# Differential-attention software pipeline: one more stage between exponentials and weight transposes, with a third probability buffer

A Trainium2 kernel in raw Bass, reviewed for correctness before it was run.

## The reference

~~~python
import math
import jax, jax.numpy as jnp
from jax import lax
import numpy as np
D_MODEL = 1024
BATCH = 1
SEQ = 256
DEPTH = 1
DEC_BATCH = 1
DEC_SEQ = 512
PAST_LEN = 128
GLA_HEADS = 4
GLA_DK = 64
GLA_DV = 128
GLA_GATE_RANK = 16
GLA_TAU = 16.0
GLA_CHUNK = 64
DIFF_HEADS = 4
DIFF_DH = 64
DIFF_DV = 2 * DIFF_DH
Q_BLOCK = 128
ROPE_THETA = 10000.0
N_EXPERTS = 16
EC_FACTOR = 2
D_EXPERT = 2 * D_MODEL
RMS_EPS = 1e-6
GLA_QK = GLA_HEADS * GLA_DK
GLA_V = GLA_HEADS * GLA_DV
DIFF_QK = DIFF_HEADS * 2 * DIFF_DH
DIFF_V = DIFF_HEADS * DIFF_DV
MIX_WIDTH = GLA_V + DIFF_V
IN_SIZES = (GLA_QK, GLA_QK, GLA_V, GLA_V, GLA_GATE_RANK, GLA_GATE_RANK, DIFF_QK, DIFF_QK, DIFF_V)
IN_WIDTH = sum(IN_SIZES)
kernel_name = "hymba_gla_diffattn_ec_moe_encoder"
def rms_norm(x, gain):
    xf = x.astype(jnp.float32)
    y = xf * lax.rsqrt(jnp.mean(xf * xf, axis=-1, keepdims=True) + RMS_EPS)
    return y * gain.astype(jnp.float32)
def lambda_init(layer):
    return 0.8 - 0.6 * math.exp(-0.3 * layer)
def apply_rope(x):
    T, dh = x.shape[1], x.shape[-1]
    inv_freq = jnp.power(ROPE_THETA, -jnp.arange(0, dh, 2, dtype=jnp.float32) / dh)
    ang = jnp.arange(T, dtype=jnp.float32)[:, None] * inv_freq[None, :]
    cos = jnp.cos(ang)[None, :, None, None, :]
    sin = jnp.sin(ang)[None, :, None, None, :]
    x1, x2 = x[..., : dh // 2], x[..., dh // 2:]
    return jnp.concatenate([x1 * cos - x2 * sin, x2 * cos + x1 * sin], axis=-1)
def gla_chunked(q, k, v, log_a, strict):
    B, T, H, DK = q.shape
    DV = v.shape[-1]
    C = GLA_CHUNK
    N = T // C
    def blk(t):
        return t.reshape(B, N, C, H, t.shape[-1]).transpose(0, 3, 1, 2, 4).astype(jnp.float32)
    q, k, v, log_a = blk(q), blk(k), blk(v), blk(log_a)
    b = jnp.cumsum(log_a, axis=3)
    b_mid = b[:, :, :, C // 2 - 1: C // 2, :]
    b_last = b[:, :, :, C - 1: C, :]
    scores = jnp.einsum('bhncd,bhnsd->bhncs', q * jnp.exp(b - b_mid), k * jnp.exp(b_mid - b))
    idx = jnp.arange(C)
    mask = (idx[:, None] > idx[None, :]) if strict else (idx[:, None] >= idx[None, :])
    scores = jnp.where(mask, scores, 0.0)
    o_intra = jnp.einsum('bhncs,bhnse->bhnce', scores, v)
    u = jnp.einsum('bhncd,bhnce->nbhde', k * jnp.exp(b_last - b), v)
    decay = jnp.exp(b_last[:, :, :, 0, :]).transpose(2, 0, 1, 3)
    def step(s, inp):
        d, du = inp
        return d[..., None] * s + du, s
    s0 = jnp.zeros((B, H, DK, DV), jnp.float32)
    _, s_prev = lax.scan(step, s0, (decay, u))
    o_inter = jnp.einsum('bhncd,nbhde->bhnce', q * jnp.exp(b), s_prev)
    o = o_intra + o_inter
    return o.transpose(0, 2, 3, 1, 4).reshape(B, T, H, DV)
def gla_mixer(q, k, v, og, lr_f, lr_b, wg_f, bg_f, wg_b, bg_b, norm_g):
    B, T, _ = q.shape
    q = q.reshape(B, T, GLA_HEADS, GLA_DK).astype(jnp.float32) * (GLA_DK ** -0.5)
    k = k.reshape(B, T, GLA_HEADS, GLA_DK)
    v = v.reshape(B, T, GLA_HEADS, GLA_DV)
    z_f = (lr_f @ wg_f).astype(jnp.float32) + bg_f.astype(jnp.float32)
    z_b = (lr_b @ wg_b).astype(jnp.float32) + bg_b.astype(jnp.float32)
    la_f = (jax.nn.log_sigmoid(z_f) / GLA_TAU).reshape(B, T, GLA_HEADS, GLA_DK)
    la_b = (jax.nn.log_sigmoid(z_b) / GLA_TAU).reshape(B, T, GLA_HEADS, GLA_DK)
    o_f = gla_chunked(q, k, v, la_f, False)
    fl = lambda t: jnp.flip(t, axis=1)
    o_b = fl(gla_chunked(fl(q), fl(k), fl(v), fl(la_b), True))
    o = rms_norm(o_f + o_b, norm_g).reshape(B, T, GLA_V)
    return o * jax.nn.silu(og.astype(jnp.float32))
def diff_attention(q, k, v, qn_g, kn_g, lq1, lk1, lq2, lk2, norm_g, lam_init):
    B, T, _ = q.shape
    q = q.reshape(B, T, DIFF_HEADS, 2, DIFF_DH)
    k = k.reshape(B, T, DIFF_HEADS, 2, DIFF_DH)
    v = v.reshape(B, T, DIFF_HEADS, DIFF_DV).astype(jnp.float32)
    q = apply_rope(rms_norm(q, qn_g)) * (DIFF_DH ** -0.5)
    k = apply_rope(rms_norm(k, kn_g))
    f32 = jnp.float32
    lam = (jnp.exp(jnp.sum(lq1.astype(f32) * lk1.astype(f32)))
           - jnp.exp(jnp.sum(lq2.astype(f32) * lk2.astype(f32))) + lam_init)
    nb = T // Q_BLOCK
    qb = q.reshape(B, nb, Q_BLOCK, DIFF_HEADS, 2, DIFF_DH).transpose(1, 0, 2, 3, 4, 5)
    def block(qblk):
        s = jnp.einsum('bqhmd,bkhmd->bhmqk', qblk, k)
        p = jax.nn.softmax(s, axis=-1)
        w = p[:, :, 0] - lam * p[:, :, 1]
        return jnp.einsum('bhqk,bkhe->bqhe', w, v)
    o = lax.map(block, qb)
    o = o.transpose(1, 0, 2, 3, 4).reshape(B, T, DIFF_HEADS, DIFF_DV)
    o = rms_norm(o, norm_g) * (1.0 - lam_init)
    return o.reshape(B, T, DIFF_V)
def expert_choice_ffn(h, w_router, w_gate, w_up, w_down):
    B, T, D = h.shape
    n = B * T
    cap = max(1, EC_FACTOR * n // N_EXPERTS)
    xt = h.reshape(n, D)
    aff = jax.nn.softmax((xt @ w_router).astype(jnp.float32), axis=-1)
    gates, idx = lax.top_k(aff.T, cap)
    xe = xt[idx]
    a = jnp.einsum('ecd,edf->ecf', xe, w_gate)
    u = jnp.einsum('ecd,edf->ecf', xe, w_up)
    ye = jnp.einsum('ecf,efd->ecd', jax.nn.silu(a) * u, w_down).astype(jnp.float32)
    ye = ye * gates[..., None]
    out = jnp.zeros((n, D), jnp.float32).at[idx.reshape(-1)].add(ye.reshape(-1, D))
    return out.reshape(B, T, D)
def encoder_layer(x, layer, norm1_g, w_in, gla_wg_f, gla_bg_f, gla_wg_b, gla_bg_b, gla_norm_g,
                  qk_norm_q, qk_norm_k, lambda_q1, lambda_k1, lambda_q2, lambda_k2, diff_norm_g,
                  w_out, norm2_g, w_router, w_gate, w_up, w_down):
    dt = x.dtype
    h = rms_norm(x, norm1_g).astype(dt)
    proj = h @ w_in
    offs = [int(o) for o in np.cumsum(IN_SIZES)[:-1]]
    gq, gk, gv, gog, glr_f, glr_b, dq, dk, dv = jnp.split(proj, offs, axis=-1)
    a = gla_mixer(gq, gk, gv, gog, glr_f, glr_b, gla_wg_f, gla_bg_f, gla_wg_b, gla_bg_b, gla_norm_g)
    d = diff_attention(dq, dk, dv, qk_norm_q, qk_norm_k, lambda_q1, lambda_k1, lambda_q2,
                       lambda_k2, diff_norm_g, lambda_init(layer))
    mix = jnp.concatenate([a, d], axis=-1).astype(dt)
    x = x + (mix @ w_out).astype(dt)
    h2 = rms_norm(x, norm2_g).astype(dt)
    x = x + expert_choice_ffn(h2, w_router, w_gate, w_up, w_down).astype(dt)
    return x
def setup_inputs(seed: int = 0) -> dict:
    key = jax.random.key(seed)
    ks = jax.random.split(key, 24)
    f32 = jnp.float32
    nrm = lambda k, shape, scale: jax.random.normal(k, shape, f32) * scale
    gain = lambda k, n: 1.0 + 0.01 * jax.random.normal(k, (DEPTH, n), f32)
    return {
        "x_prompt": jax.random.normal(ks[0], (BATCH, SEQ, D_MODEL), f32),
        "x_sample": jax.random.normal(ks[1], (DEC_BATCH, DEC_SEQ, D_MODEL), f32),
        "norm1_g": gain(ks[2], D_MODEL),
        "w_in": nrm(ks[3], (DEPTH, D_MODEL, IN_WIDTH), D_MODEL ** -0.5),
        "gla_wg_f": nrm(ks[4], (DEPTH, GLA_GATE_RANK, GLA_QK), GLA_GATE_RANK ** -0.5),
        "gla_bg_f": nrm(ks[5], (DEPTH, GLA_QK), 0.1),
        "gla_wg_b": nrm(ks[6], (DEPTH, GLA_GATE_RANK, GLA_QK), GLA_GATE_RANK ** -0.5),
        "gla_bg_b": nrm(ks[7], (DEPTH, GLA_QK), 0.1),
        "gla_norm_g": gain(ks[8], GLA_DV),
        "qk_norm_q": gain(ks[9], DIFF_DH),
        "qk_norm_k": gain(ks[10], DIFF_DH),
        "lambda_q1": nrm(ks[11], (DEPTH, DIFF_DH), 0.1),
        "lambda_k1": nrm(ks[12], (DEPTH, DIFF_DH), 0.1),
        "lambda_q2": nrm(ks[13], (DEPTH, DIFF_DH), 0.1),
        "lambda_k2": nrm(ks[14], (DEPTH, DIFF_DH), 0.1),
        "diff_norm_g": gain(ks[15], DIFF_DV),
        "w_out": nrm(ks[16], (DEPTH, MIX_WIDTH, D_MODEL), MIX_WIDTH ** -0.5),
        "norm2_g": gain(ks[17], D_MODEL),
        "w_router": nrm(ks[18], (DEPTH, D_MODEL, N_EXPERTS), D_MODEL ** -0.5),
        "w_gate": nrm(ks[19], (DEPTH, N_EXPERTS, D_MODEL, D_EXPERT), D_MODEL ** -0.5),
        "w_up": nrm(ks[20], (DEPTH, N_EXPERTS, D_MODEL, D_EXPERT), D_MODEL ** -0.5),
        "w_down": nrm(ks[21], (DEPTH, N_EXPERTS, D_EXPERT, D_MODEL), D_EXPERT ** -0.5),
    }
def reference(x_prompt, x_sample, norm1_g, w_in, gla_wg_f, gla_bg_f, gla_wg_b, gla_bg_b,
              gla_norm_g, qk_norm_q, qk_norm_k, lambda_q1, lambda_k1, lambda_q2, lambda_k2,
              diff_norm_g, w_out, norm2_g, w_router, w_gate, w_up, w_down):
    y_prompt = x_prompt
    y_sample = x_sample
    for l in range(DEPTH):
        lw = (norm1_g[l], w_in[l], gla_wg_f[l], gla_bg_f[l], gla_wg_b[l], gla_bg_b[l],
              gla_norm_g[l], qk_norm_q[l], qk_norm_k[l], lambda_q1[l], lambda_k1[l],
              lambda_q2[l], lambda_k2[l], diff_norm_g[l], w_out[l], norm2_g[l],
              w_router[l], w_gate[l], w_up[l], w_down[l])
        y_prompt = encoder_layer(y_prompt, l, *lw)
        y_sample = encoder_layer(y_sample, l, *lw)
    return (y_prompt, y_sample)
_drawn_inputs = setup_inputs
def setup_inputs(seed=0):
    import zlib
    import numpy as np
    out = dict(_drawn_inputs(seed))
    spreads = {}
    factors = {'norm1_g': 3.751,
     'gla_bg_f': 3.957,
     'gla_bg_b': 3.818,
     'gla_norm_g': 28.106,
     'qk_norm_q': 5.307,
     'qk_norm_k': 6.133,
     'lambda_k2': 2.758,
     'diff_norm_g': 97.638,
     'norm2_g': 17.052}
    for name, (base, spread) in spreads.items():
        noise = np.random.default_rng([zlib.crc32(name.encode()), seed]).standard_normal(out[name].shape)
        drawn = base * np.exp(spread * noise) if base else spread * noise
        out[name] = __import__('jax').numpy.asarray(drawn.astype(out[name].dtype))
    for name, factor in factors.items():
        out[name] = (out[name] * factor).astype(out[name].dtype)
    return out
~~~

## The kernel before

This version passed the check below.

Parts that the change does not touch are left out, as marked.

~~~python
from contextlib import ExitStack
import numpy as np
import concourse.bass as bass
from concourse import mybir
from concourse.alu_op_type import AluOpType as ALU
ACT = mybir.ActivationFunctionType
F32 = mybir.dt.float32
F32R = mybir.dt.float32r
U32 = mybir.dt.uint32
AX_X = mybir.AxisListType.X
P = 128
D = 1024
KD = D // P
T_PROMPT, T_SAMPLE = 256, 512
TOK = T_PROMPT + T_SAMPLE
NT = TOK // P
GROUPS = ((0, 2), (2, 4))
HEADS = 4
DK, DV = 64, 128
RANK = 16
CHUNK = 64
NCH = TOK // CHUNK
SL = 512
C_QK, C_V, C_OG, C_LR = 0, 512, 1024, 1536
C_DQ, C_DK, C_DV = 1568, 2080, 2592
SLICES = (C_QK, C_DQ, C_DK, C_V, C_DV, C_OG)
EPS = 1e-6
TAU = 16.0
LAM_INIT = 0.2
NE = 16
FE = 2 * D
CAP_P, CAP_S = 2 * T_PROMPT // NE, 2 * T_SAMPLE // NE
CAP = CAP_P + CAP_S
NPAIR = NE // 2
FS = 512
NS = FE // FS
FC = FS // P
RAW = 8
CONV = 4
AHEAD = 3
TW = 2048
def tile_plan():
# ... lines 43 to 49 left out
    for n, u in enumerate(body):
        plan.append(u)
        if u == ("tok", 4, NT - 1):
            plan += [("gate", 0, 0), ("gate", 0, 1)]
        if n >= lag and n - lag < 2 * NT:
            v = n - lag
            plan.append(("rope", v // NT, v % NT))
# ... lines 57 to 77 left out
def build(nc, a, y_prompt, y_sample, h2_dram):
    ctx = ExitStack()
    with ctx:
        def sb(name, shape, dt=F32):
            return ctx.enter_context(nc.sbuf_tensor(name, shape, dt))
        def sem(name):
            return ctx.enter_context(nc.semaphore(name))
        ps = ctx.enter_context(nc.psum_tensor("ps", [P, 8, 512], F32))
# ... lines 86 to 94 left out
        X = at("X", 131072, [P, NT, D])
        HT = at("HT", 155648, [P, KD, TOK])
# ... lines 97 to 116 left out
        XE = at("XE", 180224, [P, D])
# ... lines 118 to 137 left out
        W = [ring[:, s, :].rearrange("p (k n) -> p k n", k=KD) for s in range(2)]
        o = 2 * 4096
        Q = part(o, 3072).rearrange("p (h t) -> p h t", h=HEADS); o += 3072
        K = part(o, 3072).rearrange("p (h t) -> p h t", h=HEADS); o += 3072
        V = part(o, 3072).rearrange("p (t n) -> p t n", t=NT); o += 3072
        VD = part(o, 3072).rearrange("p (t n) -> p t n", t=NT); o += 3072
        OG = part(o, 3072).rearrange("p (t n) -> p t n", t=NT); o += 3072
        QT = part(o, 3072).rearrange("p (h t) -> p h t", h=HEADS); o += 3072
        KT = part(o, 3072).rearrange("p (h t) -> p h t", h=HEADS); o += 3072
        OA = part(o, 3072).rearrange("p (t n) -> p t n", t=NT); o += 3072
        assert o == 8 * 4096
        OD = K.rearrange("p h t -> p (h t)").rearrange("p (t n) -> p t n", t=NT)
# ... lines 150 to 154 left out
        t2 = [part(0, SL, hnf), part(SL, SL, hnf)]
        gains = OG[:, 0, 0:256].rearrange("p (m d) -> p m d", m=4)
        lamv = OG[:, 0, 256:512].rearrange("p (m d) -> p m d", m=4)
        tabf = tabs[:].rearrange("p a b c -> p (a b c)")
        htf = HT[:].rearrange("p k t -> p (k t)")
        zT1, zT2, cum = (part(4096 + n * TOK, TOK) for n in range(3))
        qtil = [part(4096 + 3 * TOK, TOK), part(0, TOK, htf)]
        ktil = [part(4096 + 4 * TOK, TOK), part(TOK, TOK, htf)]
        qhat = [part(0, TOK, tabf), part(2 * TOK, TOK, htf)]
        khat = [part(2 * D - TOK, TOK, hnf), part(3 * TOK, TOK, htf)]
        khT = [part(0, TOK).rearrange("p (t c) -> p t c", t=NT),
               part(4 * TOK, TOK, htf).rearrange("p (t c) -> p t c", t=NT)]
        states = [part(TOK, NCH * DV).rearrange("p (n e) -> p n e", n=NCH),
                  part(5 * TOK, NCH * DV, htf).rearrange("p (n e) -> p n e", n=NCH)]
        Ssb = [part(0, TOK, hnf).rearrange("p (t c) -> p t c", t=NT),
               part(7 * TOK, TOK, htf).rearrange("p (t c) -> p t c", t=NT)]
        bmid = part(TOK, NCH, hnf)
        blast = part(TOK + NCH, NCH, hnf)
        decay = [part(TOK + (2 + n) * NCH, NCH, hnf) for n in range(2)]
        qf = Q.rearrange("p h t -> p (h t)")
        prob = [part(0, 1024, qf).rearrange("p (m n) -> p m n", m=2),
                part(1024, 1024, qf).rearrange("p (m n) -> p m n", m=2)]
        wmix = [part(2048, 512, qf), part(2560, 512, qf)]
        wT = [part(1024, 512, hnf).rearrange("p (t c) -> p t c", t=4),
              part(1536, 512, hnf).rearrange("p (t c) -> p t c", t=4)]
        square = [part(0, SL, hnf), part(SL, SL, hnf)]
        h2T = [part(n * D, D, qf).rearrange("p (k c) -> p k c", k=KD) for n in range(2)]
        junk = part(2 * D, D, qf)
        junk1 = ring[:, 6, 0:1024]
        iota = scanm[:]
        aff = lrT[0:NE, :]
        topv = part(0, CAP, tabf)[0:NE]
        topf = part(CAP, CAP, tabf)[0:NE]
        topi = part(2 * CAP, CAP, tabf)[0:NE].bitcast(U32)
        gidx = part(3 * CAP, NE + 1, tabf).bitcast(U32)
        grow = part(3 * CAP + 24, NE, tabf)
        gate = part(3 * CAP + 48, NE, tabf)
        def slice_raw(n, k):
            if n % 2 == 0:
                return W[1][:, k, :]
            if k < 6:
                return (OA if n == len(SLICES) - 1 else OG)[:, k, :]
            return gnorm[:, (k - 6) * SL:(k - 5) * SL]
        def slice_low(n, k):
            if n % 2 == 0:
                return wil[:, k, :]
            if k < 6:
                return (wil_oa if n == len(SLICES) - 1 else wil_og)[:, k, :]
            return wil_gn[:, k - 6, :]
        def wout_high(f, k):
# ... lines 205 to 228 left out
        s_kt, s_ktc, s_sc, s_pred, s_u, s_st, s_o, s_oc = (sem(n) for n in
            ("keys_turned", "keys_copied", "gla_scores", "gla_masked", "state_updates", "states_done",
             "gla_out", "gla_out_copied"))
        s_s, s_mx, s_p, s_w, s_wt, s_wtc, s_pv, s_pvc = (sem(n) for n in
            ("scores", "row_max", "exps", "weights_mixed", "weights_turned", "weights_copied", "attn_out",
             "attn_out_copied"))
        s_c, s_cm = sem("mix_factor"), sem("second_map_scaled")
        s_ego, s_vare, s_rte, s_mix = sem("exp_gate"), sem("variance_heads"), sem("root_heads"), sem("mixed")
        s_mt, s_mta, s_mtd, s_op, s_x1 = (sem(n) for n in
# ... lines 238 to 255 left out
        UNITS = tile_plan()
        NCONST = 20
# ... lines 258 to 267 left out
        LR_COPIED = sum(evacuated_by(k[0]) == "act" for k in UNITS[:UNITS.index(("lr", 0, 1)) + 1])
        NEXT_SLICE = {slice_end(n - 1): n for n in range(1, len(SLICES))}
        n_free_a = sum(evacuated_by(k[0]) == "act" for k in UNITS)
        n_free_d = sum(evacuated_by(k[0]) == "dve" for k in UNITS)
        TILES = weight_plan()
        NTI = len(TILES)
        assert NTI % RAW == 0 and NTI % CONV == 0
        place = {t: n for n, t in enumerate(TILES)}
        def tile_used(i, kind, q):
            return s_used, NTI * i + (place[kind, q, 1] + 1)
        ATT = [(g, h, t) for g in range(2) for t in range(GROUPS[g][1]) for h in range(HEADS)]
        block = ctx.enter_context(nc.Block())
        @block.sync
        def _(sp):
# ... lines 282 to 285 left out
            def load_slice(n):
# ... lines 287 to 291 left out
                else:
                    sp.dma_start((OA if n == len(SLICES) - 1 else OG), src[:, 0:6, :]).then_inc(s_win[1], 16)
                    sp.dma_start(gnorm[:].rearrange("p (k n) -> p k n", k=2), src[:, 6:8, :])\
                        .then_inc(s_win[1], 16)
# ... lines 296 to 300 left out
            sp.wait_ge(s_lamd, 1)
            for n in range(1, len(SLICES)):
                load_slice(n)
            sp.wait_ge(s_unit, len(UNITS))
            for t in range(NT):
                src = a["x_prompt"][0] if t < 2 else a["x_sample"][0]
# ... lines 307 to 348 left out
        def _(pool):
# ... lines 350 to 356 left out
            for v in range(2 * NT):
# ... lines 358 to 361 left out
                B = tabs[:, 2 * s + 1, pos, :]
# ... lines 363 to 394 left out
        def _(pe):
# ... lines 396 to 415 left out
            for u, (kind, s, t) in enumerate(UNITS):
# ... lines 417 to 419 left out
                if kind == "qk":
                    t0, n = GROUPS[t]
                    for k in range(KD):
                        if s == 0 and t == 0:
                            slice_ready(0, k)
                        mm = three(ps[:, b, 0:n * P].rearrange("p (t c) -> p t c", t=n),
# ... lines 426 to 429 left out
                elif kind == "lr":
                    if t == 0:
                        pe.wait_ge(s_lrh, 1)
                        pe.wait_ge(s_lrl, 1)
                    t0, n = GROUPS[t]
                    for k in range(KD):
                        mm = three(ps[0:2 * RANK, b, 0:n * P].rearrange("p (t c) -> p t c", t=n),
# ... lines 437 to 440 left out
                elif kind == "gate":
                    t0, n = GROUPS[t]
                    if t == 0:
                        pe.wait_ge(s_wg, 32)
# ... lines 445 to 463 left out
            def gate_logits(h):
                pe.wait_ge(s_zb, 2 * h)
                for g, (t0, n) in enumerate(GROUPS):
                    pe.matmul(ps[:, g, 0:n * P], wg[:, h, :], lrT[:, t0 * P:(t0 + n) * P],
                              start=True, stop=True).then_inc(s_z, 1)
            for h in range(HEADS):
# ... lines 470 to 472 left out
                def scores(g):
                    t0, n = GROUPS[g]
                    if 2 * h + g >= 1:
                        pe.wait_ge(s_pred, 2 * h + g)
# ... lines 477 to 482 left out
                def updates(g):
                    t0, n = GROUPS[g]
                    pe.wait_ge(s_ktc, 2 * h + g + 1)
                    if 2 * h + g >= 1:
# ... lines 487 to 493 left out
                def outputs(g):
                    t0, n = GROUPS[g]
                    pe.wait_ge(s_pred, 2 * h + g + 1)
                    pe.wait_ge(s_st, 2 * h + g + 1)
# ... lines 498 to 503 left out
                            c = 2 * (t0 + t) + odd
                            mm = pe.matmul(ps[odd * CHUNK:(odd + 1) * CHUNK, 4 + g, t * P:(t + 1) * P],
                                           qhat[b][:, c * CHUNK:(c + 1) * CHUNK], states[b][:, c, :],
                                           start=False, stop=True, skip_group_check=True)
                    mm.then_inc(s_o, 1)
                pe.wait_ge(s_qt, 2 * (h + 1))
                scores(0)
                pe.wait_ge(s_kh, h + 1)
                for g, (t0, n) in enumerate(GROUPS):
                    if h >= 1:
                        pe.wait_ge(s_oc, 2 * (h - 1) + g + 1)
                    for t in range(n):
                        mm = pe.transpose(ps[:, 4 + g, t * P:(t + 1) * P],
                                          khat[b][:, (t0 + t) * P:(t0 + t + 1) * P], ident[:])
                    mm.then_inc(s_kt, 1)
                updates(0)
                scores(1)
                updates(1)
                outputs(0)
                outputs(1)
            pe.wait_ge(s_oc, 2 * HEADS)
            for i in range(len(ATT) + 3):
                if i < len(ATT):
                    g, h, t = ATT[i]
                    t0, n = GROUPS[g]
                    if i >= 3:
                        pe.wait_ge(s_p, 2 * (i - 2))
                    for m in range(2):
                        r = slice(m * DK, (m + 1) * DK)
                        mm = pe.matmul(ps[:, 2 * (i % 3) + m, 0:n * P],
                                       QT[r, h, (t0 + t) * P:(t0 + t + 1) * P],
                                       KT[r, h, t0 * P:(t0 + n) * P], start=True, stop=True)
                    mm.then_inc(s_s, 1)
                if 2 <= i < len(ATT) + 2:
                    v = i - 2
                    n = GROUPS[ATT[v][0]][1]
                    pe.wait_ge(s_w, v + 1)
                    if v >= 1:
                        pe.wait_ge(s_wtc, v)
                    for k in range(n):
                        mm = pe.transpose(ps[:, 6, k * P:(k + 1) * P],
                                          wmix[v % 2][:, k * P:(k + 1) * P], ident[:])
                    mm.then_inc(s_wt, 1)
                if i >= 3:
                    v = i - 3
                    g, h, t = ATT[v]
                    t0, n = GROUPS[g]
                    pe.wait_ge(s_wtc, v + 1)
                    if v >= 1:
                        pe.wait_ge(s_pvc, v)
                    for k in range(n):
                        mm = pe.matmul(ps[:, 7, 0:DV], wT[v % 2][:, k, :],
                                       VD[:, t0 + k, h * DV:(h + 1) * DV], start=(k == 0), stop=(k == n - 1))
                    mm.then_inc(s_pv, 1)
            def turn(src, b0, done):
                for k in range(KD):
                    mm = pe.transpose(ps[:, b0 + k // 4, (k % 4) * P:(k % 4 + 1) * P], src(k), ident[:])
                    if k % 4 == 3:
                        mm.then_inc(done, 1)
            for t in range(NT + 3):
                if t < NT:
                    pe.wait_ge(s_mix, 2 * t + 2)
                    if t >= 1:
                        pe.wait_ge(s_mtd, 2 * t)
                    turn(lambda k: (OA if k < 4 else OD)[:, t, (k % 4) * P:(k % 4 + 1) * P], 0, s_mt)
                if 1 <= t <= NT:
                    v = t - 1
                    if v == 0:
                        pe.wait_ge(s_pvc, len(ATT))
                        pe.wait_ge(s_wtc, len(ATT))
                    pe.wait_ge(s_mtd, 2 * (v + 1))
                    for f in range(2):
# ... lines 576 to 623 left out
            def use_tile(i, n):
# ... lines 625 to 635 left out
                else:
                    h_, l_ = (w[:, c, :].rearrange("p (f d) -> p f d", f=2) for w in (wh, wl))
                    s = q % NS
                    for f in range(2):
                        ff = 2 * part_ + f
                        for half in range(2):
                            d = slice(half * 512, (half + 1) * 512)
                            mm = products(ps[0:CAP, 4 + half, :], (gTh[:, ff, :], gTl[:, ff, :]),
                                          h_[:, f, d], l_[:, f, d], s == 0 and ff == 0,
                                          s == NS - 1 and ff == FC - 1)
                mm.then_inc(s_used, 1)
            def turn_hidden(i, q):
# ... lines 648 to 654 left out
            def pair(i, last):
                for q in range(2 * NS):
# ... lines 657 to 662 left out
                    if q >= 1:
                        turn_hidden(i, q - 1)
                    turns = q % NS == 1 and not (last and q > NS)
                    if turns:
                        turn_rows(2 * i + (q // NS + 1), 0, None)
# ... lines 668 to 684 left out
                for u in range(2 * NT):
                    t, half = u // 2, u % 2
                    if u >= len(banks):
                        pe.wait_ge(s_acc, 2 * NT * i + (u - len(banks) + 1))
                    for j in range(2):
                        for part_ in (Yh, Yl):
                            mm = pe.matmul(ps[:, banks[u % len(banks)], :], sel[j][0:CAP, t * P:(t + 1) * P],
                                           part_[j][0:CAP, half * 512:(half + 1) * 512],
                                           start=(j == 0 and part_ is Yh), stop=(j == 1 and part_ is Yl))
                    mm.then_inc(s_scat, 1)
                pe.wait_ge(s_acc, 2 * NT * i + 2 * NT)
# ... lines 696 to 701 left out
        def _(act):
# ... lines 703 to 715 left out
            ):
                with nc.allow_non_contiguous_dma(reason="256 gate biases, one a partition and head"):
                    act.dma_start(dst, src).then_inc(s_const, 16)
                n += 1
# ... lines 720 to 738 left out
            act.wait_ge(s_lamd, 1)
            act.activation(nlam[:, 2:4], nlam[:, 0:2], ACT.Exp).then_inc(s_lame, 1)
            for t in range(NT + 1):
                if t < NT:
# ... lines 743 to 752 left out
            def softplus(h):
                act.wait_ge(s_absz, h + 1)
                ch.link(act.activation(zT2, zT2, ACT.Exp, scale=-1.0))
                act.activation(zT2, zT2, ACT.Ln, bias=1.0).then_inc(s_sp, 1)
            def factors(h):
                b = h % 2
                act.wait_ge(s_dmid, h + 1)
                if h >= 2:
                    act.wait_ge(s_sc, 2 * (h - 1))
                act.activation(qtil[b], zT1, ACT.Exp, scale=1.0 / TAU)
                act.activation(ktil[b], zT1, ACT.Exp, scale=-1.0 / TAU).then_inc(s_e1, 1)
                if h >= 2:
                    act.wait_ge(s_o, 2 * (h - 1))
                act.activation(qhat[b], cum, ACT.Exp, scale=1.0 / TAU).then_inc(s_e3, 1)
                act.wait_ge(s_dlast, h + 1)
                if h >= 2:
                    act.wait_ge(s_kt, 2 * (h - 1))
                    act.wait_ge(s_st, 2 * (h - 1))
                act.activation(khat[b], zT2, ACT.Exp, scale=1.0 / TAU).then_inc(s_e4, 1)
                act.activation(decay[b], blast, ACT.Exp, scale=1.0 / TAU).then_inc(s_dec, 1)
            for u, (kind, s, t) in enumerate(UNITS):
                b = u % 8
# ... lines 775 to 777 left out
                if kind == "qk":
                    t0, n = (0, T_PROMPT) if t == 0 else (T_PROMPT, T_SAMPLE)
                    dst, sc = (Q, DK ** -0.5) if s < 2 else (K, 1.0)
                    for half in range(2):
                        h = 2 * (s % 2) + half
                        src = ps[half * DK:(half + 1) * DK, b, 0:n]
                        act.mul(dst[0:DK, h, t0:t0 + n], src, sc)
                        last = act.mul(dst[DK:P, h, t0:t0 + n], src, sc)
                    last.then_inc(s_free_a, 1)
                elif kind == "lr":
# ... lines 788 to 807 left out
                    act.copy(dst[:, t, :], ps[:, b, :]).then_inc(s_free_a, 1)
            for h in range(HEADS):
                for g, (t0, n) in enumerate(GROUPS):
                    act.wait_ge(s_kt, 2 * h + g + 1)
                    if h >= 2:
                        act.wait_ge(s_u, 2 * (h - 2) + g + 1)
                    act.copy(khT[h % 2][:, t0:t0 + n, :], ps[:, 4 + g, 0:n * P]
                             .rearrange("p (t c) -> p t c", t=n)).then_inc(s_ktc, 1)
                if h + 1 < HEADS:
                    softplus(h + 1)
                    factors(h + 1)
                else:
                    act.wait_ge(s_free_a, n_free_a)
                    act.activation(OG, OG, ACT.Silu).then_inc(s_ego, 1)
                for g, (t0, n) in enumerate(GROUPS):
                    act.wait_ge(s_o, 2 * h + g + 1)
                    act.copy(OA[:, t0:t0 + n, h * DV:(h + 1) * DV], ps[:, 4 + g, 0:n * P]
                             .rearrange("p (t c) -> p t c", t=n)).then_inc(s_oc, 1)
            def wout_high_part(f, k):
                act.wait_ge(s_wout, 32)
                act.copy(wout_high(f, k), W[f][:, k, :]).then_inc(s_woh, 1)
            for i in range(len(ATT) + 3):
                if i < len(ATT):
                    g, h, t = ATT[i]
                    n = GROUPS[g][1] * P
                    act.wait_ge(s_mx, i + 1)
                    if i >= 2:
                        act.wait_ge(s_w, i - 1)
                    for m in range(2):
                        act.activation(prob[i % 2][:, m, 0:n], ps[:, 2 * (i % 3) + m, 0:n], ACT.Exp,
                                       bias=st[:, 56 + 2 * (i % 2) + m:57 + 2 * (i % 2) + m],
                                       accum_out=st[:, 60 + 2 * (i % 2) + m:61 + 2 * (i % 2) + m]).then_inc(s_p, 1)
                if 1 <= i <= len(ATT):
                    v = i - 1
                    n = GROUPS[ATT[v][0]][1] * P
                    b = 2 * (v % 2)
                    act.wait_ge(s_c, v + 1)
                    if v >= 2:
                        act.wait_ge(s_wt, v - 1)
                    act.mul(wmix[v % 2][:, 0:n], prob[v % 2][:, 1, 0:n], st[:, 164 + b:165 + b]).then_inc(s_cm, 1)
                if 2 <= i < len(ATT) + 2:
                    v = i - 2
                    n = GROUPS[ATT[v][0]][1]
                    act.wait_ge(s_wt, v + 1)
                    if v >= 2:
                        act.wait_ge(s_pv, v - 1)
                    act.copy(wT[v % 2][:, 0:n, :], ps[:, 6, 0:n * P]
                             .rearrange("p (t c) -> p t c", t=n)).then_inc(s_wtc, 1)
                if i >= 3:
                    v = i - 3
                    g, h, t = ATT[v]
                    act.wait_ge(s_pv, v + 1)
                    act.copy(OD[:, GROUPS[g][0] + t, h * DV:(h + 1) * DV], ps[:, 7, 0:DV]).then_inc(s_pvc, 1)
                if 6 <= i < 6 + 2 * KD and i % 2 == 0:
                    wout_high_part(0, (i - 6) // 2)
            act.wait_ge(s_vare, 1)
            act.activation(st[:, 112:160], st[:, 64:112], ACT.Sqrt).then_inc(s_rte, 1)
            act.wait_ge(s_s, len(ATT))
            for k in range(KD):
                wout_high_part(1, k)
            for t in range(NT + 2):
                if t < NT:
                    for f in range(2):
                        act.wait_ge(s_mt, 2 * t + f + 1)
                        act.copy(HTh[:, 4 * f:4 * f + 4, t * P:(t + 1) * P],
                                 ps[:, f, :].rearrange("p (k c) -> p k c", k=4)).then_inc(s_mta, 1)
                if 1 <= t <= NT:
                    v = t - 1
                    act.wait_ge(s_x1, 2 * (v + 1))
                    act.activation(junk, X[:, v, :], ACT.Square, accum_out=st[:, v:v + 1]).then_inc(s_ss2, 1)
                    act.wait_ge(s_var2, v + 1)
# ... lines 879 to 886 left out
            act.wait_ge(s_lmx, 1)
            act.activation(st[:, 64:160], st[:, 64:160], ACT.Exp).then_inc(s_lex, 1)
            def split(i, n):
                act.wait_ge(s_land[n % RAW], i * (16 * NTI // RAW) + 16 * (n // RAW + 1))
                if not (isinstance(i, int) and i == 0 and n < CONV):
                    act.wait_ge(s_used, i * NTI + (n - CONV + 1))
                act.copy(wh[:, n % CONV, :], raw[:, n % RAW, :]).then_inc(s_wh, 1)
# ... lines 894 to 897 left out
            def y_copy(i, j):
                act.wait_ge(s_sel, 2 * i + (j + 1))
                act.wait_ge(*tile_used(i, "d", NS * (j + 1) - 1))
                for half in range(2):
                    act.mul(Yh[j][0:CAP, half * 512:(half + 1) * 512], ps[0:CAP, 4 + half, :],
                            cur[0:CAP, 1:2]).then_inc(s_yh, 1)
            def pair(i, last):
                for n in range(NTI):
                    kind, q, part_ = TILES[n]
                    if part_ == 0 and kind == "u" and q >= 1:
                        act.wait_ge(s_hT, 8 * i + q)
                        act.copy(gTh[:], ps[:, 6, 0:FC * CAP].rearrange("p (f c) -> p f c", f=FC))\
                            .then_inc(s_gth, 1)
                    turns = kind in "ud" and q % NS == (1 if kind == "u" else 0) and part_ == 0 \
                        and (kind == "u" or q % NS == 0) and not (last and q >= NS)
                    if turns:
                        e = 2 * i + (q // NS + 1)
                        xt_copy(e, 0 if kind == "u" else 1, (q // NS + 1) % 2)
                    if n >= 1 and TILES[n - 1][0] == "u" and TILES[n - 1][2] == 1:
                        qq = TILES[n - 1][1]
                        act.wait_ge(*tile_used(i, "u", qq))
                        act.activation(hid[0:CAP], ps[0:CAP, qq % 2, :], ACT.Silu).then_inc(s_silu, 1)
                    if n >= 1 and TILES[n - 1] == ("d", NS - 1, 1):
                        y_copy(i, 0)
                    if n == place["d", 2 * NS - 1, 0]:
                        act.wait_ge(s_hT, 8 * i + 2 * NS)
                        act.copy(gTh[:], ps[:, 6, 0:FC * CAP].rearrange("p (f c) -> p f c", f=FC))\
                            .then_inc(s_gth, 1)
                    if not (last and n + AHEAD >= NTI):
                        split(i, n + AHEAD) if n + AHEAD < NTI else split(i + 1, n + AHEAD - NTI)
                y_copy(i, 1)
# ... lines 929 to 936 left out
        def _(dve):
# ... lines 938 to 981 left out
            def logits(h):
                if h >= 1:
                    dve.wait_ge(s_e1, h)
                for g, (t0, n) in enumerate(GROUPS):
                    if h >= 1:
                        dve.wait_ge(s_z, 2 * (h - 1) + g + 1)
# ... lines 988 to 1025 left out
            for u, (kind, s, t) in enumerate(UNITS):
                if u + 1 in NEXT_SLICE:
                    if NEXT_SLICE[u + 1] == 4:
                        rope_add(2 * NT - 1)
                    low_parts(NEXT_SLICE[u + 1])
                if kind == "gate" and t == 1:
                    logits(0)
                    sums(0)
# ... lines 1034 to 1058 left out
                ch.link(dve.tensor_tensor(t1[v % 2].rearrange("p (m c) -> p m c", m=8),
                                          yr[v % 2].rearrange("p (m c) -> p m c", m=8),
                                          tabs[:, 2 * s, pos, :].unsqueeze(1).broadcast_to([P, 8, DK]),
                                          ALU.mult))
            dve.wait_ge(s_unit, len(UNITS))
            for b in range(2):
                ch.mark(dve.memset(Ssb[b], 0.0))
                ch.link(dve.memset(states[b], 0.0))
            def mask(h, g):
                t0, n = GROUPS[g]
                dve.wait_ge(s_sc, 2 * h + g + 1)
                if h >= 2:
# ... lines 1071 to 1078 left out
            def carry(h, g):
                t0, n = GROUPS[g]
                b = h % 2
                dve.wait_ge(s_u, 2 * h + g + 1)
# ... lines 1083 to 1108 left out
            hsums = st[:, 64:112].rearrange("p (t m) -> p t m", t=NT)
            roots = st[:, 112:160].rearrange("p (t m) -> p t m", t=NT)
            heads = lambda x: x.rearrange("p (h c) -> p h c", h=HEADS)
            def head_squares(o_, m, t):
                ch.link(dve.tensor_tensor(square[m], o_[:, t, :], o_[:, t, :], ALU.mult))
            def head_sums(o_, m, t):
                ch.mark(dve.tensor_reduce(hsums[:, t, 4 * m:4 * m + 4], heads(square[m]), AX_X, ALU.add))
            def head_gain(o_, m, t):
                ch.mark(dve.tensor_tensor(heads(o_[:, t, :]), heads(o_[:, t, :]),
                                          og_gain[:, m, :].unsqueeze(1).broadcast_to([P, HEADS, DV]), ALU.mult))
            def head_gate(t):
                ch.own()
                ch.mark(dve.tensor_tensor(OA[:, t, :], OA[:, t, :], OG[:, t, :], ALU.mult))
            def beside(i):
                if i == 0:
                    dve.wait_ge(s_oc, 2 * HEADS)
                    dve.wait_ge(s_ego, 1)
                if i < 4 * NT:
                    t = i // 4
                    ch.own()
                    (head_squares, head_sums, head_gain, lambda o_, m, t: head_gate(t))[i % 4](OA, 0, t)
                if i >= 7 and (i - 7) % 4 == 0 and (i - 7) // 4 < NT:
                    t = (i - 7) // 4
                    dve.wait_ge(s_pvc, 4 * (t + 1))
                    head_squares(OD, 1, t)
                    head_sums(OD, 1, t)
                    head_gain(OD, 1, t)
            def wout_low_part(f, k):
                dve.wait_ge(s_woh, KD * f + k + 1)
                dve.tensor_tensor(wout_low[f][:, k, :], W[f][:, k, :], wout_high(f, k).bitcast(F32),
                                  ALU.subtract).then_inc(s_wol, 1)
            for i in range(len(ATT) + 1):
                if i < len(ATT):
                    n = GROUPS[ATT[i][0]][1] * P
                    b, b3 = 2 * (i % 2), 2 * (i % 3)
                    dve.wait_ge(s_s, i + 1)
                    if i >= 2:
                        dve.wait_ge(s_p, 2 * (i - 1))
                    dve.tensor_reduce(st[:, 56 + b:58 + b], ps[:, b3:b3 + 2, 0:n], AX_X, ALU.max, negate=True)\
                        .then_inc(s_mx, 1)
                if i >= 1:
                    v = i - 1
                    n = GROUPS[ATT[v][0]][1] * P
                    b = 2 * (v % 2)
                    dve.wait_ge(s_p, 2 * v + 2)
                    ch.link(dve.reciprocal(st[:, 160 + b:162 + b], st[:, 60 + b:62 + b]))
                    dve.tensor_tensor(st[:, 164 + b:165 + b], st[:, 161 + b:162 + b], nlam[:, 0:1],
                                      ALU.mult).then_inc(s_c, 1)
                    beside(v)
                    dve.wait_ge(s_cm, v + 1)
                    dve.scalar_tensor_tensor(wmix[v % 2][:, 0:n], prob[v % 2][:, 0, 0:n],
                                             st[:, 160 + b:161 + b], wmix[v % 2][:, 0:n],
                                             ALU.mult, ALU.add).then_inc(s_w, 1)
                if 8 <= i < 8 + 2 * KD and i % 2 == 0:
                    wout_low_part(0, (i - 8) // 2)
            beside(4 * NT + 3)
            ch.own()
            dve.tensor_scalar(st[:, 64:112], st[:, 64:112], 1.0 / DV, EPS, ALU.mult, ALU.add).then_inc(s_vare, 1)
            dve.wait_ge(s_rte, 1)
            ch.link(dve.reciprocal(st[:, 112:160], st[:, 112:160]))
            def scale_heads(t):
                for m, o_ in enumerate((OA, OD)):
                    dve.tensor_tensor(heads(o_[:, t, :]), heads(o_[:, t, :]),
                                      roots[:, t, 4 * m:4 * m + 4].unsqueeze(2).broadcast_to([P, HEADS, DV]),
                                      ALU.mult).then_inc(s_mix, 1)
            scale_heads(0)
            for t in range(NT + 2):
                if t + 1 < NT:
                    scale_heads(t + 1)
                if t < NT:
                    for f in range(2):
                        dve.wait_ge(s_mta, 2 * t + f + 1)
                        dve.tensor_tensor(MTl[:, t, 4 * f:4 * f + 4, :],
                                          ps[:, f, :].rearrange("p (k c) -> p k c", k=4),
                                          HTh[:, 4 * f:4 * f + 4, t * P:(t + 1) * P].bitcast(F32),
                                          ALU.subtract).then_inc(s_mtd, 1)
                if t == 0:
# ... lines 1186 to 1270 left out
            def pair(i, last):
                for n in range(NTI):
                    kind, q, part_ = TILES[n]
                    if n == 0:
                        next_rows(i, 0)
                        selection(i, 0)
                    if part_ == 0 and kind == "u" and q >= 1:
                        dve.wait_ge(s_gth, 8 * i + q)
                        dve.tensor_tensor(gTl[:], ps[:, 6, 0:FC * CAP].rearrange("p (f c) -> p f c", f=FC),
                                          gTh[:].bitcast(F32), ALU.subtract).then_inc(s_gtl, 1)
                    turns = kind in "ud" and q % NS == (1 if kind == "u" else 0) and part_ == 0 \
                        and (kind == "u" or q % NS == 0) and not (last and q >= NS)
                    if turns:
                        e = 2 * i + (q // NS + 1)
                        xt_copy(e, 0 if kind == "u" else 1, (q // NS + 1) % 2)
                        if kind == "d" and q == 0 and not last:
                            next_rows(i, 1)
                    if n >= 1 and TILES[n - 1][0] == "u" and TILES[n - 1][2] == 1:
                        qq = TILES[n - 1][1]
                        dve.wait_ge(s_silu, 8 * i + (qq + 1))
                        dve.tensor_tensor(hid[0:CAP], hid[0:CAP], ps[0:CAP, 2 + qq % 2, :], ALU.mult)\
                            .then_inc(s_hid, 1)
                    if n >= 1 and TILES[n - 1] == ("d", NS - 1, 1):
                        y_copy(i, 0)
                        dve.wait_ge(s_yl, 4 * i + 2)
                        selection(i, 1)
                    if n == place["d", 2 * NS - 1, 0]:
                        dve.wait_ge(s_gth, 8 * i + 2 * NS)
                        dve.tensor_tensor(gTl[:], ps[:, 6, 0:FC * CAP].rearrange("p (f c) -> p f c", f=FC),
                                          gTh[:].bitcast(F32), ALU.subtract).then_inc(s_gtl, 1)
                    if not (last and n + AHEAD >= NTI):
                        split(i, n + AHEAD) if n + AHEAD < NTI else split(i + 1, n + AHEAD - NTI)
                y_copy(i, 1)
                banks = (0, 1, 2, 3, 6, 7)
                for u in range(2 * NT):
                    dve.wait_ge(s_scat, 2 * NT * i + (u + 1))
                    x = X[:, u // 2, (u % 2) * 512:(u % 2 + 1) * 512]
                    dve.tensor_tensor(x, x, ps[:, banks[u % len(banks)], :], ALU.add).then_inc(s_acc, 1)
            xt_copy(0, 0, 0)
            xt_copy(0, 1, 0)
# ... lines 1311 to 1320 left out
_INPUTS = ("x_prompt", "x_sample", "norm1_g", "w_in", "gla_wg_f", "gla_bg_f", "gla_wg_b", "gla_bg_b",
           "gla_norm_g", "qk_norm_q", "qk_norm_k", "lambda_q1", "lambda_k1", "lambda_q2", "lambda_k2",
           "diff_norm_g", "w_out", "norm2_g", "w_router", "w_gate", "w_up", "w_down")
def shape_constants():
# ... lines 1325 to 1328 left out
    A = np.concatenate([cos, cos], 1).reshape(4, P, DK).transpose(1, 0, 2)
    B = np.concatenate([-sin, sin], 1).reshape(4, P, DK).transpose(1, 0, 2)
# ... lines 1331 to 1340 left out
def kernel(**inputs):
# ... lines 1342 to 1347 left out
    for name, x in data.items():
        arrays[f"in_{name}"] = x
        aps[name] = nc.dram_tensor(f"in_{name}", x.shape, mybir.dt.from_np(x.dtype), kind="ExternalInput").ap()
    y_prompt = nc.dram_tensor("y_prompt", (1, T_PROMPT, D), F32, kind="ExternalOutput").ap()
    y_sample = nc.dram_tensor("y_sample", (1, T_SAMPLE, D), F32, kind="ExternalOutput").ap()
    h2 = nc.dram_tensor("h2_rows", (TOK, D), F32, kind="Internal").ap()
# ... lines 1354 to 1357 left out
~~~

## The change

The attention loop is deepened by one stage, so that the Vector engine's mixing of the two softmax maps for step v runs a trip after the row factors for v are formed. It then no longer waits on the Scalar engine's scaling within the same trip. A third `prob` buffer, placed in the idle `HT` region, lets the exponentials run one step further ahead. The transposes, value products and output copies move one trip later on the Tensor and Scalar engines, and the head-norm work in `beside` is shifted to match.

~~~diff
--- before.py
+++ after.py
@@ -172,9 +172,10 @@
         blast = part(TOK + NCH, NCH, hnf)
         decay = [part(TOK + (2 + n) * NCH, NCH, hnf) for n in range(2)]
         qf = Q.rearrange("p h t -> p (h t)")
         prob = [part(0, 1024, qf).rearrange("p (m n) -> p m n", m=2),
-                part(1024, 1024, qf).rearrange("p (m n) -> p m n", m=2)]
+                part(1024, 1024, qf).rearrange("p (m n) -> p m n", m=2),
+                part(0, 1024, htf).rearrange("p (m n) -> p m n", m=2)]
         wmix = [part(2048, 512, qf), part(2560, 512, qf)]
         wT = [part(1024, 512, hnf).rearrange("p (t c) -> p t c", t=4),
               part(1536, 512, hnf).rearrange("p (t c) -> p t c", t=4)]
         square = [part(0, SL, hnf), part(SL, SL, hnf)]
@@ -521,9 +522,9 @@
                 updates(1)
                 outputs(0)
                 outputs(1)
             pe.wait_ge(s_oc, 2 * HEADS)
-            for i in range(len(ATT) + 3):
+            for i in range(len(ATT) + 4):
                 if i < len(ATT):
                     g, h, t = ATT[i]
                     t0, n = GROUPS[g]
                     if i >= 3:
@@ -533,20 +534,20 @@
                         mm = pe.matmul(ps[:, 2 * (i % 3) + m, 0:n * P],
                                        QT[r, h, (t0 + t) * P:(t0 + t + 1) * P],
                                        KT[r, h, t0 * P:(t0 + n) * P], start=True, stop=True)
                     mm.then_inc(s_s, 1)
-                if 2 <= i < len(ATT) + 2:
-                    v = i - 2
+                if 3 <= i < len(ATT) + 3:
+                    v = i - 3
                     n = GROUPS[ATT[v][0]][1]
                     pe.wait_ge(s_w, v + 1)
                     if v >= 1:
                         pe.wait_ge(s_wtc, v)
                     for k in range(n):
                         mm = pe.transpose(ps[:, 6, k * P:(k + 1) * P],
                                           wmix[v % 2][:, k * P:(k + 1) * P], ident[:])
                     mm.then_inc(s_wt, 1)
-                if i >= 3:
-                    v = i - 3
+                if i >= 4:
+                    v = i - 4
                     g, h, t = ATT[v]
                     t0, n = GROUPS[g]
                     pe.wait_ge(s_wtc, v + 1)
                     if v >= 1:
@@ -825,17 +826,17 @@
                              .rearrange("p (t c) -> p t c", t=n)).then_inc(s_oc, 1)
             def wout_high_part(f, k):
                 act.wait_ge(s_wout, 32)
                 act.copy(wout_high(f, k), W[f][:, k, :]).then_inc(s_woh, 1)
-            for i in range(len(ATT) + 3):
+            for i in range(len(ATT) + 4):
                 if i < len(ATT):
                     g, h, t = ATT[i]
                     n = GROUPS[g][1] * P
                     act.wait_ge(s_mx, i + 1)
-                    if i >= 2:
-                        act.wait_ge(s_w, i - 1)
+                    if i >= 3:
+                        act.wait_ge(s_w, i - 2)
                     for m in range(2):
-                        act.activation(prob[i % 2][:, m, 0:n], ps[:, 2 * (i % 3) + m, 0:n], ACT.Exp,
+                        act.activation(prob[i % 3][:, m, 0:n], ps[:, 2 * (i % 3) + m, 0:n], ACT.Exp,
                                        bias=st[:, 56 + 2 * (i % 2) + m:57 + 2 * (i % 2) + m],
                                        accum_out=st[:, 60 + 2 * (i % 2) + m:61 + 2 * (i % 2) + m]).then_inc(s_p, 1)
                 if 1 <= i <= len(ATT):
                     v = i - 1
@@ -843,19 +844,19 @@
                     b = 2 * (v % 2)
                     act.wait_ge(s_c, v + 1)
                     if v >= 2:
                         act.wait_ge(s_wt, v - 1)
-                    act.mul(wmix[v % 2][:, 0:n], prob[v % 2][:, 1, 0:n], st[:, 164 + b:165 + b]).then_inc(s_cm, 1)
-                if 2 <= i < len(ATT) + 2:
-                    v = i - 2
+                    act.mul(wmix[v % 2][:, 0:n], prob[v % 3][:, 1, 0:n], st[:, 164 + b:165 + b]).then_inc(s_cm, 1)
+                if 3 <= i < len(ATT) + 3:
+                    v = i - 3
                     n = GROUPS[ATT[v][0]][1]
                     act.wait_ge(s_wt, v + 1)
                     if v >= 2:
                         act.wait_ge(s_pv, v - 1)
                     act.copy(wT[v % 2][:, 0:n, :], ps[:, 6, 0:n * P]
                              .rearrange("p (t c) -> p t c", t=n)).then_inc(s_wtc, 1)
-                if i >= 3:
-                    v = i - 3
+                if i >= 4:
+                    v = i - 4
                     g, h, t = ATT[v]
                     act.wait_ge(s_pv, v + 1)
                     act.copy(OD[:, GROUPS[g][0] + t, h * DV:(h + 1) * DV], ps[:, 7, 0:DV]).then_inc(s_pvc, 1)
                 if 6 <= i < 6 + 2 * KD and i % 2 == 0:
@@ -1126,43 +1127,48 @@
                 if i < 4 * NT:
                     t = i // 4
                     ch.own()
                     (head_squares, head_sums, head_gain, lambda o_, m, t: head_gate(t))[i % 4](OA, 0, t)
-                if i >= 7 and (i - 7) % 4 == 0 and (i - 7) // 4 < NT:
-                    t = (i - 7) // 4
+                if i >= 8 and (i - 8) % 4 == 0:
+                    t = (i - 8) // 4
                     dve.wait_ge(s_pvc, 4 * (t + 1))
                     head_squares(OD, 1, t)
                     head_sums(OD, 1, t)
                     head_gain(OD, 1, t)
             def wout_low_part(f, k):
                 dve.wait_ge(s_woh, KD * f + k + 1)
                 dve.tensor_tensor(wout_low[f][:, k, :], W[f][:, k, :], wout_high(f, k).bitcast(F32),
                                   ALU.subtract).then_inc(s_wol, 1)
-            for i in range(len(ATT) + 1):
+            for i in range(len(ATT) + 2):
                 if i < len(ATT):
                     n = GROUPS[ATT[i][0]][1] * P
                     b, b3 = 2 * (i % 2), 2 * (i % 3)
                     dve.wait_ge(s_s, i + 1)
                     if i >= 2:
                         dve.wait_ge(s_p, 2 * (i - 1))
                     dve.tensor_reduce(st[:, 56 + b:58 + b], ps[:, b3:b3 + 2, 0:n], AX_X, ALU.max, negate=True)\
                         .then_inc(s_mx, 1)
-                if i >= 1:
+                if 1 <= i <= len(ATT):
                     v = i - 1
-                    n = GROUPS[ATT[v][0]][1] * P
                     b = 2 * (v % 2)
                     dve.wait_ge(s_p, 2 * v + 2)
                     ch.link(dve.reciprocal(st[:, 160 + b:162 + b], st[:, 60 + b:62 + b]))
                     dve.tensor_tensor(st[:, 164 + b:165 + b], st[:, 161 + b:162 + b], nlam[:, 0:1],
                                       ALU.mult).then_inc(s_c, 1)
-                    beside(v)
+                if i >= 2:
+                    v = i - 2
+                    n = GROUPS[ATT[v][0]][1] * P
+                    b = 2 * (v % 2)
                     dve.wait_ge(s_cm, v + 1)
-                    dve.scalar_tensor_tensor(wmix[v % 2][:, 0:n], prob[v % 2][:, 0, 0:n],
+                    dve.scalar_tensor_tensor(wmix[v % 2][:, 0:n], prob[v % 3][:, 0, 0:n],
                                              st[:, 160 + b:161 + b], wmix[v % 2][:, 0:n],
                                              ALU.mult, ALU.add).then_inc(s_w, 1)
+                if 1 <= i <= len(ATT):
+                    beside(i - 1)
                 if 8 <= i < 8 + 2 * KD and i % 2 == 0:
                     wout_low_part(0, (i - 8) // 2)
-            beside(4 * NT + 3)
+            for t in (NT - 2, NT - 1):
+                beside(4 * t + 8)
             ch.own()
             dve.tensor_scalar(st[:, 64:112], st[:, 64:112], 1.0 / DV, EPS, ALU.mult, ALU.add).then_inc(s_vare, 1)
             dve.wait_ge(s_rte, 1)
             ch.link(dve.reciprocal(st[:, 112:160], st[:, 112:160]))
~~~

## The check

The check is the build for the chip, then a run in the instruction-level simulator with its race detector on. The run must end, and the outputs must be finite and agree with the reference within bounds. The ways it can end:

A. it passes
B. a data race: two accesses to the same memory (SBUF, PSUM or DRAM) that nothing orders, a PSUM bank conflict among them
C. a semaphore race: a wait that different increments can meet, or an increment or clear that is not ordered with a wait and can change what the wait sees
D. deadlock or hang: instructions wait on each other for ever, whether the build finds the cycle, the simulator stops, or the run times out
E. NaN or inf turns up in an output or on the way
F. wrong values: finite, but they differ from the reference by more than the check allows
G. a read of memory that was never written or still holds another tile's data, or an access out of bounds
H. the build refuses the kernel: no space, an operand or instruction that the hardware rules do not allow, or a check of the builder such as low-precision accumulation
I. the chip stops the program with an error

## The review, before the run

`ATT` has 2·4 + 4·4 = 24 steps and `NT` is 6.

**Trip counts.**
- Tensor and Scalar engines run 28 trips. The transpose and `wT` copy of v=23 fall on trip 26; the value product and `OD` copy fall on trip 27.
- Vector runs 26 trips. The reciprocal of v=23 is on trip 24 and its mix on trip 25.
- `s_w`, `s_wt`, `s_wtc`, `s_pv` and `s_pvc` each reach 24, and `s_p` reaches 48.
- `beside` is called with 0..23, then 24 and 28. OD tiles 0..3 come at 8, 12, 16, 20, and tiles 4 and 5 from the explicit loop. Every tile is handled once.

**Deadlock.**
- Vector trip i mixes v=i-2 and needs `s_cm` = i-1, which is Scalar trip i-1.
- Scalar trip i scales v=i-1. It needs `s_c` = i (Vector trip i, issued before that trip's mix) and `s_wt` = i-2 (Tensor trip i). The latter needs `s_w` = i-2 from Vector trip i-1.
- `exp(i)` needs `s_w` = i-2, also from Vector trip i-1.
- `beside(8+4t)` on trip i=9+4t needs `s_pvc` = i-5. That is the `OD` copy of v=i-6, on Scalar trip i-2.
- No wait points forward, so there is no cycle.

**`prob`, three deep.** `exp(i)` overwrites the buffer of step i-3. `act.wait_ge(s_w, i - 2)` means mix(i-3) is done, and that mix had waited on `s_cm`, so both readers are finished. All three uses index with `% 3`. Each read covers `0:n`, which the same step wrote.

**The new region.** `part(0, 1024, htf)` overlaps `qtil[1]` and part of `ktil[1]`, last read by the scores of GLA head 3. The Tensor engine issues attention scores after those. `s_s`, then `s_mx`, order them before `exp(2)`. The later writer is presumably `HTh` on the same bytes. Its first copy follows `s_mt`, behind `s_mix` and the last `s_wt`, so mix(23) has finished. GLA scratch fills all of `HT`, so an earlier tenant there is unlikely. A hidden `wout_high` placement in `HT` would collide, but could not survive the later `HTh` writes.

**`wmix` and `wT`.** Scaling v waits for `s_wt` = v-1, so the transpose of v-2 has read the buffer. The `wT` copy waits for `s_pv` = v-1. Two buffers still suffice.

**PSUM.** Banks 0–5 are guarded by `s_p`, bank 6 by `s_wtc`, and bank 7 by `s_pvc`. None is newly shared.

**Statistics.**
- Columns 60–63: `exp(i)` rewrites sums read by reciprocal(i-2). Scalar already waited for `s_c` = i-1 on its previous trip, and the reciprocal is linked before that increment.
- Columns 164–167: rewritten on trip v+3, after mix(v) on trip v+2 waited for `s_cm`.
- Columns 160–163: mix(v) reads `st[:, 160 + b:161 + b]` on trip v+2. The next trip's reciprocal(v+2) writes the same column. Formerly `s_w` through `exp` ordered this pair. Now `exp(v+2)` proves only mix(v-1). For v=0, `beside(1)` waits in `ch.own()` only for marks made before mix(0) and then marks, so Vector program order alone separates the two.

**`square[1]`.** `beside(24)` ends with `head_sums(OD, 1, 4)` and a gain. `beside(28)` then overwrites `square[1]` after waiting for `s_pvc` 24, which no longer depends on that sum. `ch.own()` is skipped because i ≥ 24. This too is read-then-write on one engine.

Both remaining pairs are write-after-read on the Vector engine. The Trainium skill's VectorE page reports stale data for an unguarded read after a write; its PSUM page calls the Vector queue strict FIFO. An earlier instruction's reads therefore precede a later one's writes. The true read-after-write pairs keep a link, a mark with `own`, or a semaphore path. A detector that demands a completion semaphore even for same-engine write-after-read would reject columns 160–163 first.

**Numerics.** Operands and operations are unchanged; only their order moves. `ch.own()` before the variance step still covers all sums.

The place deserving least trust is the two-deep reciprocal columns 160–163, followed by the `beside(24)`/`beside(28)` pair.

A 0.64, B 0.25, C 0.01, D 0.03, E 0.01, F 0.03, G 0.01, H 0.01, I 0.01

Forecast: A

## The result

The version failed with a data race.

~~~text
RaceCondition: Single-core race (core 0)
WRITE(st_93) without proper synchronization with prior op READ(st_93) which is DVE instruction #323, but this WRITE is only synchronized with DVE instructions through #321.
Prior Instruction I-6701 : DVE TensorScalarPtr wait:S[second_map_scaled]>=1 out=[dt.float32@ring_49_set+10240:[[32768, 128], [1, 256]]] in=[dt.float32@ring_49_set+8192:[[32768, 128], [1, 256]], dt.float32@st_93_set+160:[[192, 128], [1, 1]], dt.float32@ring_49_set+10240:[[32768, 128], [1, 256]]] op0=AluOpType.mult reverse0=False op1=AluOpType.add reverse1=False apply_transpose=False is_tensor_scalar_addr=False is_scalar_tensor_tensor=True is_tensor_tensor_scan=False negate_second_output=False  update:S[weights_mixed]++1
Current Instruction I-6708 : DVE Reciprocal wait:S[exps]>=6 out=[dt.float32@st_93_set+160:[[192, 128], [1, 2]]] in=[dt.float32@st_93_set+60:[[192, 128], [1, 2]]]  update:S[dve_step]++1
~~~

## The repair

A later version passed the same check. Against the failing version:

~~~diff
--- before.py
+++ after.py
@@ -1145,34 +1145,37 @@
                     dve.wait_ge(s_s, i + 1)
                     if i >= 2:
                         dve.wait_ge(s_p, 2 * (i - 1))
                     dve.tensor_reduce(st[:, 56 + b:58 + b], ps[:, b3:b3 + 2, 0:n], AX_X, ALU.max, negate=True)\
                         .then_inc(s_mx, 1)
                 if 1 <= i <= len(ATT):
                     v = i - 1
                     b = 2 * (v % 2)
                     dve.wait_ge(s_p, 2 * v + 2)
+                    if v >= 2:
+                        dve.wait_ge(s_w, v - 1)
                     ch.link(dve.reciprocal(st[:, 160 + b:162 + b], st[:, 60 + b:62 + b]))
                     dve.tensor_tensor(st[:, 164 + b:165 + b], st[:, 161 + b:162 + b], nlam[:, 0:1],
                                       ALU.mult).then_inc(s_c, 1)
                 if i >= 2:
                     v = i - 2
                     n = GROUPS[ATT[v][0]][1] * P
                     b = 2 * (v % 2)
                     dve.wait_ge(s_cm, v + 1)
                     dve.scalar_tensor_tensor(wmix[v % 2][:, 0:n], prob[v % 3][:, 0, 0:n],
                                              st[:, 160 + b:161 + b], wmix[v % 2][:, 0:n],
                                              ALU.mult, ALU.add).then_inc(s_w, 1)
                 if 1 <= i <= len(ATT):
                     beside(i - 1)
                 if 8 <= i < 8 + 2 * KD and i % 2 == 0:
                     wout_low_part(0, (i - 8) // 2)
             for t in (NT - 2, NT - 1):
+                ch.own()
                 beside(4 * t + 8)
             ch.own()
             dve.tensor_scalar(st[:, 64:112], st[:, 64:112], 1.0 / DV, EPS, ALU.mult, ALU.add).then_inc(s_vare, 1)
             dve.wait_ge(s_rte, 1)
             ch.link(dve.reciprocal(st[:, 112:160], st[:, 112:160]))
             def scale_heads(t):
                 for m, o_ in enumerate((OA, OD)):
                     dve.tensor_tensor(heads(o_[:, t, :]), heads(o_[:, t, :]),
                                       roots[:, t, 4 * m:4 * m + 4].unsqueeze(2).broadcast_to([P, HEADS, DV]),
~~~

## Which parts matter

Each of these was run through the same check:

- only the part of the repair at lines 1154 to 1154 (from `ch.link(dve.reciprocal(st[:, 160 + b:162 + b], st[:, 60 + b:62 + b]))`) of the failing version: failed with a data race ("RaceCondition: Single-core race (core 0) / WRITE(hn_77) without proper synchronization with prior op READ(hn_77) which is DVE instruction #456, but this WRITE is only synchronized with DVE instructions through #455. / Prior Instruction I-7017 : DVE TensorReduce wait:S[dve_step]>=143 out=[dt.float32@st_93_set+100:[[192, 128], [1, 4]]] in=[dt.float32@hn_77_set+512:[[2048, 128], [128, 4], [1, 128]]] op=AluOpType.add axis=AxisListType.X  update:S[dve_step]++1")
- only the part of the repair at lines 1170 to 1170 (from `beside(4 * t + 8)`) of the failing version: failed with a data race, as before

## Why

**The fault.** On the Vector engine, `reciprocal(v)` writes columns 160–161 or 162–163 of `st`, chosen by `b = 2 * (v % 2)`. The last reader of those columns before the write is the mix of step v-2, through `st[:, 160 + b:161 + b]`. The change removed the semaphore path between the two.

**Before the change.** Mix(v-2) ran on trip v-1. `exp(v)` on the Scalar engine waited `act.wait_ge(s_w, i - 1)`, that is, for v-1 mixes, the last of them mix(v-2). `reciprocal(v)` waited for `s_p` ≥ 2v+2, so it inherited that completion.

**After the change.** Mix(v-2) runs on Vector trip v and `reciprocal(v)` on trip v+1. A third `prob` buffer let the Scalar wait drop to `act.wait_ge(s_w, i - 2)`, which proves only mix(v-3). The buffer needs no more than that. The `st` columns stayed two deep and had depended on the old count.

**The message.**
- Prior instruction: it waits `second_map_scaled>=1`, so v+1 = 1 and it is mix(0) on trip 2. It reads `st_93_set+160`.
- Current instruction: it waits `exps>=6`, so 2v+2 = 6 and it is `reciprocal(2)` on trip 3. It writes two columns from 160.
- `exp(2)` has no `s_w` wait, because `if i >= 3` is false. Its `s_mx` ≥ 3 reaches back to the `tensor_reduce` of trip 2, which precedes mix(0).
- "Through #321" fits `reciprocal(1)`, whose link the next instruction waits for, with `s_c`'s product as #322 and mix(0) as #323. The `ch` helpers are left out, so this numbering is inferred.

**The second race.** With only the first part of the repair, the run stops at a write that is not ordered with an earlier read of `hn_77_set+512`, which is `square[1]`. The reading instruction writes `st` column 100 = 64 + 8·4 + 4, so it is `head_sums(OD, 1, 4)` in `beside(24)`. The write must be `head_squares(OD, 1, 5)` in `beside(28)`.

In the old code `beside(23)` came before mix(23), so `s_pvc` ≥ 24 implied that the sum was finished. Now `beside` follows the mix, and `beside(24)` runs after the loop. `s_pvc` ≥ 24 reaches back only to mix(23), and `ch.own()` inside `beside` is skipped for i ≥ 24.

**The repair.** `dve.wait_ge(s_w, v - 1)` before the reciprocal waits for mix(v-2) to complete, which restores the lost edge. It cannot block for ever, since mix(v-2) was issued one trip earlier on the same engine. `ch.own()` before each tail `beside` orders the second pair.

Each part alone still failed with a race, so both are needed. The first is a completion wait; that `ch.own()` is one too is inferred, since its body is left out. Neither changes the accesses themselves.

**Not settled.** `ch.own()` before `beside(24)`, the first pass of the tail loop, may be redundant, because `beside(21)` to `beside(23)` each call it already. A version with it only before `beside(28)` was not run. Which trips after v=2 would also be reported is not shown, since each run printed one race.

## On a chip

Harm on a chip is not shown. Both pairs are a read followed by a write on one in-order Vector queue, with at least one other Vector instruction between them in the code. The Trainium skill's VectorE page (DVE Perf Modes) measures stale data only for an unguarded read after a write, and it does say that a next operation that is not held starts before the earlier one has drained, so it does not prove this case safe either.

## The review in hindsight

The review found the cause and chose another letter. It named both races, including the loss of the `s_w` path "through `exp`", the failing step v=0, and the skipped `ch.own()`. It even said which one a strict detector would reject first.

The wrong step is: "its PSUM page calls the Vector queue strict FIFO. An earlier instruction's reads therefore precede a later one's writes." A statement about queue order was taken as ordering that the check would accept. The review itself wrote that "Vector program order alone separates the two", and then closed the suspicion with an argument about hardware instead of a line of code. The check was declared as a run with a race detector on, so the question was whether a semaphore orders the pair.

The code pointed the other way. Vector instructions are chained to one another with `ch.link`, `ch.mark` and `ch.own()`, although they share one queue. The passing version also had a semaphore path for each of the two pairs: `act.wait_ge(s_w, i - 1)` for the columns, and mix(23) after `beside(23)` for `square[1]`. Finding that the change removed both, with nothing put in their place, should have made B the leading letter.

## What to carry to other kernels

When a pipeline is deepened and a wait is loosened because one buffer gained a copy, list every other buffer that relied on the old wait; here the reciprocal columns stayed two deep while `prob` went to three. When work moves past an instruction that increments a semaphore, a wait for that increment no longer covers the moved work, as with `beside` and the mix. This race detector reported two writes after reads on the Vector engine that only program order separated, so look for a semaphore path between the two instructions of each such pair.
